# A change to a kernel

A Trainium2 kernel in Tile. Each change is traced through the code before it is run; then its result is given, and at the end why.

## The inputs

From the reference program:

~~~python
D_MODEL = 1024
BATCH = 1
SEQ = 1024
DEPTH = 1
GRID_W = 64
CTX_LEN = 256
MLSTM_HEADS = 4
MLSTM_DH = 128
MLSTM_W = MLSTM_HEADS * MLSTM_DH
MLSTM_CHUNK = 64
QK_CONV = 3
N_GATES = 4 * MLSTM_HEADS
ATTN_HEADS = 8
KV_HEADS = 2
ATTN_DH = 64
ATTN_W = ATTN_HEADS * ATTN_DH
KV_W = KV_HEADS * ATTN_DH
GQA_GROUP = ATTN_HEADS // KV_HEADS
WINDOW = 128
ATTN_BLOCK = 128
ROPE_BASE = 10000.0
ROPE_AXIS_PAIRS = ATTN_DH // 4
MIX_W = MLSTM_W + ATTN_W
IN_SPLITS = (2 * MLSTM_W, 3 * MLSTM_W, 4 * MLSTM_W, 4 * MLSTM_W + N_GATES,
             4 * MLSTM_W + N_GATES + ATTN_W, 4 * MLSTM_W + N_GATES + ATTN_W + KV_W)
IN_COLS = 4 * MLSTM_W + N_GATES + ATTN_W + 2 * KV_W
D_FF = 2816
FFN_CONV = 3
EPS = 1e-6
POOL_WINDOWS = (2, 4, 8, 16)
POOL_GROUP = D_MODEL // 8
POOL_WIDTH = len(POOL_WINDOWS) * POOL_GROUP
DIL_PAIRS = ((128, 1), (512, 4), (2048, 16))
DIL_HEADS_PER_GROUP = 4
DIL_HEADS = len(DIL_PAIRS) * DIL_HEADS_PER_GROUP
DIL_HEAD_DIM = 64
REL_BUCKETS = 32
def setup_inputs(seed=0):
    out = dict(first_inputs(seed))
    for name, value in second_inputs(seed + 1).items():
        if name != "x":
            out[name + "_2"] = value
    return out
def setup_inputs(seed=0):
    import zlib
    import numpy as np
    out = dict(_drawn_inputs(seed))
    spreads = {}
    factors = {'ctx': 2.746,
     'norm_mix': 8.0,
     'norm_ffn': 7.132,
     'qk_conv_b': 64.0,
     'mlstm_norm': 8.0,
     'attn_sink': 8.0,
     'ffn_conv_b': 8.0,
     'attn_norm_g_2': 4.157,
     'pool_scale_2': 6.547,
     's5_a_re_2': 64.0,
     's5_a_im_2': 28.352,
     's5_log_dt_2': 30.144,
     's5_b_re_2': 40.448,
     's5_b_im_2': 39.688,
     's5_c_re_2': 40.776,
     's5_c_im_2': 39.776,
     'ffn_norm_g_2': 13.094,
     'final_norm_g_2': 8.019,
     'rel_bias_2': 3.092}
    for name, (base, spread) in spreads.items():
        noise = np.random.default_rng([zlib.crc32(name.encode()), seed]).standard_normal(out[name].shape)
        drawn = base * np.exp(spread * noise) if base else spread * noise
        out[name] = jnp.asarray(drawn.astype(out[name].dtype))
    for name, factor in factors.items():
        out[name] = (out[name] * factor).astype(out[name].dtype)
    return out
~~~

## The kernel

This version passes the check below. Parts that the changes do not touch are left out, as marked.

~~~python
import math
from contextlib import ExitStack
import numpy as np
import concourse.bass as bass
import concourse.tile as tile
from concourse import mybir
F32 = mybir.dt.float32
F32R = mybir.dt.float32r
BF16 = mybir.dt.bfloat16
AF = mybir.ActivationFunctionType
ALU = mybir.AluOpType
AX = mybir.AxisListType
PSUM = bass.MemoryType.PSUM
DRAM = bass.MemoryType.DRAM
P = 128
D = 1024
T = 1024
HT = 512
KC = D // P
SLOT = 8 * 129
NCTX = 256
EPS = 1e-6
NEG = -1e30
TWO_PI_PARTS = (6.28125, float(np.float32(0.0019353071)) , 2 * math.pi - 6.28125 - float(np.float32(0.0019353071)))
LN2_PARTS = (0.693359375, -2.12194440e-4)
PIECES1 = (5, 5, 4, 4, 4)
def fm(w):
    k, m = w.shape
    return np.ascontiguousarray(
        w.reshape(k // P, P, m // P, P).transpose(2, 1, 0, 3).reshape(m // P, P, k)
    )
def cols(v):
    return np.ascontiguousarray(v.reshape(-1, P).T)
CONST_W = {}
def const_f32():
    parts = []
    idx = np.arange(P)
    ident = np.eye(P)
    parts.append(("ident", ident))
    parts.append(("nident", -ident))
    parts.append(("rev", ident[::-1]))
    parts.append(("triu", (idx[:, None] <= idx[None, :]) * 1.0))
    parts.append(("tril", (idx[:, None] >= idx[None, :]) * 1.0))
    q, c = idx[:, None], idx[None, :]
    z = np.zeros((P, P))
    prev = np.where(c >= q, 0.0, NEG)
    nxt = np.where(c <= q, 0.0, NEG)
    parts.append(("wmask", np.concatenate([z, z, prev, z, nxt], 1)))
    p = np.arange(P)
    d_, i_, h_ = p // 64, (p % 64) // 4, p % 4
    parts.append(("sel8", (d_ * 4 + h_)[:, None] == np.arange(8)[None, :]))
    parts.append(("oh16", i_[:, None] == np.arange(16)[None, :]))
    selt = np.zeros((P, P))
# ... lines 54 to 65 left out
CONST = const_f32()
# ... lines 67 to 75 left out
        ax, half, i = d // 32, (d % 32) // 16, d % 16
# ... lines 77 to 107 left out
def layout(i):
    A = {}
# ... lines 110 to 117 left out
    W = 512
# ... lines 119 to 133 left out
    A["small"] = np.ascontiguousarray(
        np.concatenate(
            [
                cols(i["norm_mix"][0]),
                cols(i["norm_ffn"][0]),
                cols(i["final_norm"]),
                cols(cw[0]),
                cols(cw[1]),
# ... lines 142 to 161 left out
    o1, o2, o3 = 512, 512 + 3 * 768, 512 + 3 * 768 + 1536
    A["w_sbqk"] = fm(w2[:, o2 : o2 + 1024])
    A["w_sbv"] = np.ascontiguousarray(w2[:, o2 + 1024 : o3].reshape(KC, P, 512))
    wd = w2[:, o1:o2].reshape(D, 3, 3, 256)
    A["w_dqk"] = np.concatenate([fm(wd[:, :2, g].reshape(D, 512)) for g in range(3)], 0)
# ... lines 167 to 197 left out
SM = {}
_o = 0
for _n, _w in (
    ("norm_mix", 8),
    ("norm_ffn", 8),
    ("final_norm", 8),
    ("cw0", 8),
    ("cw1", 8),
# ... lines 206 to 215 left out
class Kern:
    def __init__(self, ctx, tc, A, OUT, dbg):
        self.ctx, self.tc, self.nc, self.A, self.OUT, self.dbg = ctx, tc, tc.nc, A, OUT, dbg
        self.n = 0
        pool = lambda name, bufs, **k: ctx.enter_context(tc.tile_pool(name=name, bufs=bufs, **k))
        self.cp = pool("cp", 1)
        self.wp = pool("wp", 2)
        self.s4 = pool("s4", 31)
        self.sm = pool("sm", 3)
        self.mm = pool("mm", 2, space=PSUM)
        self.ax = pool("ax", 4, space=PSUM)
        self.dp = pool("dp", 1, space=DRAM)
    def nm(self, s):
        self.n += 1
        return f"{s}_{self.n}"
    def big(self, name="t", dt=F32):
        return self.slot(name, dt)[:, 0:T]
    def slot(self, name="t", dt=F32):
        return self.s4.tile([P, SLOT], dt, tag="s4", name=self.nm(name))
    def small(self, w, name="c", bufs=None):
        return self.sm.tile([P, w], F32, tag=f"sm{w}", name=self.nm(name), bufs=bufs or 4)
    def pmm(self):
        return self.mm.tile([P, T], F32, tag="mm", name=self.nm("mm"))
    def pax(self, w=512):
        return self.ax.tile([P, w], F32, tag="ax", name=self.nm("ax"))
    def c(self, name):
        o, w = CONST_W[name]
        return self.const[:, o : o + w]
    def smc(self, name, j):
        o, w = SM[name]
        return self.smalls[:, o + j : o + j + 1]
    def fill(self):
        if self.todo:
            b, m = self.todo.pop(0)
            self.gd[b, m] = self.spill("gd", self.gate(b, m))
    def setup(self):
        self.gd, self.todo = {}, [(b, m) for b in range(4) for m in range(KC)]
        nc, cp, A = self.nc, self.cp, self.A
# ... lines 254 to 256 left out
        self.const = cp.tile([P, CONST.shape[1]], F32, name="const")
        nc.sync.dma_start(self.const, A["const"])
        n = A["small"].shape[1]
        self.smalls = cp.tile([P, n], F32, name="smalls")
        nc.sync.dma_start(self.smalls, A["small"])
        self.ones = cp.tile([P, P], F32, name="ones")
        nc.vector.memset(self.ones, 1.0)
        self.identb = cp.tile([P, P], BF16, name="identb")
        nc.vector.tensor_copy(self.identb, self.c("ident"))
    def load_w(self, src, kw):
        nc = self.nc
        w = self.wp.tile([P, kw], F32, tag="w", name=self.nm("w"), bufs=3)
        nc.sync.dma_start(w, src)
        hi = self.wp.tile([P, kw], F32R, tag="wh", name=self.nm("wh"))
        lo = self.wp.tile([P, kw], F32R, tag="wl", name=self.nm("wl"))
        nc.scalar.activation(hi, w, AF.Copy)
        nc.vector.tensor_tensor(lo, w, hi.bitcast(F32), ALU.subtract)
        return hi, lo
    def gemm(self, hi, lo, targets, first=True, last=True, k0=0):
        nc = self.nc
        n = len(targets[0][1])
        for k in range(n):
            wh = hi[:, (k0 + k) * P : (k0 + k + 1) * P]
            wl = lo[:, (k0 + k) * P : (k0 + k + 1) * P]
            s = first and k == 0
            e = last and k == n - 1
            for ps, xh, xl in targets:
                nc.tensor.matmul(ps, lhsT=wh, rhs=xh[k], start=s, stop=False)
            for ps, xh, xl in targets:
                nc.tensor.matmul(ps, lhsT=wh, rhs=xl[k], start=False, stop=False)
            for ps, xh, xl in targets:
                nc.tensor.matmul(ps, lhsT=wl, rhs=xh[k], start=False, stop=e)
    def halves(self, ts):
        return [[t[:, h * HT : (h + 1) * HT] for t in ts] for h in range(2)]
    def xtargets(self, ps, xh, xl):
        return [(ps[:, h * HT : (h + 1) * HT], xh[h], xl[h]) for h in range(2)]
    def half_tiles(self, n, name, dt=F32R):
        out = []
        for k in range(0, n, 2):
            t = self.big(name, dt)
            out += [t[:, 0:HT], t[:, HT:T]]
        return out[:n]
    def split(self, src, hi, lo, scale=None):
        nc = self.nc
        if scale is None:
            nc.scalar.activation(hi, src, AF.Copy)
            nc.vector.tensor_tensor(lo, src, hi.bitcast(F32), ALU.subtract)
        else:
            nc.scalar.activation(hi, src, AF.Copy, scale=scale)
            nc.vector.scalar_tensor_tensor(lo, src, scale, hi.bitcast(F32), ALU.mult, ALU.subtract)
    def rsqrt(self, y, v, w):
        nc = self.nc
        I32 = mybir.dt.int32
        g = self.sm.tile([P, w], I32, tag=f"smi{w}", name=self.nm("rg"))
# ... lines 311 to 315 left out
        for _ in range(3):
            nc.vector.tensor_tensor(t, y, y, ALU.mult)
            nc.vector.tensor_tensor(t, t, hv, ALU.mult)
            nc.vector.scalar_tensor_tensor(y, t, 1.5, y, ALU.add, ALU.mult)
    def sumsq(self, acc, x, first, g=None, eng=None):
        nc = self.nc
        kw = {} if g is None else {"scale": g}
        if first:
            nc.scalar.activation(acc, x, AF.Square, **kw)
        else:
            sq = self.big("sq")[:, : x.shape[-1]]
            nc.scalar.activation(sq, x, AF.Square, **kw)
            (eng or nc.vector).tensor_tensor(acc, acc, sq, ALU.add)
    def colsum(self, acc):
        nc = self.nc
        nb = acc.shape[-1] // P
        ps = self.pax(2 * nb)
        for b in range(nb):
            nc.tensor.matmul(ps[:, 2 * b : 2 * b + 2], lhsT=acc[:, b * P : (b + 1) * P], rhs=self.ones[:, 0:2], start=True, stop=True)
        return ps[:, 0 : 2 * nb : 2]
    def bcast(self, out, y):
        nc = self.nc
        nb = out.shape[-1] // P
        ps = self.pax()
        for b in range(nb):
            nc.tensor.matmul(ps[:, b * P : (b + 1) * P], lhsT=y[:, b : b + 1].to_broadcast([P, P]), rhs=self.c("ident"), start=True, stop=True)
        nc.scalar.activation(out, ps[:, : nb * P], AF.Copy)
    def rstd(self, out, acc):
        nc = self.nc
        nb = acc.shape[-1] // P
        v, y = self.small(nb, "v"), self.small(nb, "y")
        nc.vector.tensor_scalar(v, self.colsum(acc), 1.0 / D, EPS, ALU.mult, ALU.add)
        self.rsqrt(y, v, nb)
        self.bcast(out, y)
    def rstd_twice(self, out1, out2, acc, accg):
        nc = self.nc
        nb = acc.shape[-1] // P
        v, r1, r2, w = (self.small(nb, n) for n in ("v", "r1", "r2", "w"))
        cg = self.colsum(accg)
        nc.vector.tensor_scalar(v, self.colsum(acc), 1.0 / D, EPS, ALU.mult, ALU.add)
        self.rsqrt(r1, v, nb)
        nc.vector.tensor_tensor(w, r1, r1, ALU.mult)
        nc.vector.tensor_tensor(w, cg, w, ALU.mult)
        nc.vector.tensor_scalar(w, w, 1.0 / D, EPS, ALU.mult, ALU.add)
        self.rsqrt(r2, w, nb)
        nc.vector.tensor_tensor(r2, r2, r1, ALU.mult)
        self.bcast(out2, r2)
        self.bcast(out1, r1)
    def norm_split(self, x, r, g, s, hi, lo, eng=None):
        nc = self.nc
        w = x.shape[-1]
        t = self.big("nt")[:, :w]
        if s is None:
            nc.vector.scalar_tensor_tensor(t, x, g, r, ALU.mult, ALU.mult)
        else:
            (eng or nc.vector).tensor_tensor(t, x, r, ALU.mult)
            nc.scalar.activation(t, t, AF.Identity, scale=g, bias=s)
        nc.scalar.activation(hi, t, AF.Copy)
        nc.vector.tensor_tensor(lo, t, hi.bitcast(F32), ALU.subtract)
    def dump(self, name, ap):
        if self.dbg and name in self.dbg:
            self.nc.sync.dma_start(self.dbg[name], ap)
    def ada_setup(self, pp, n):
        nc, A = self.nc, self.A
        t = pp.tile([P, D], F32, name="csil") if n == "c" else pp.tile([P, T], F32, tag="wtl", name=self.nm("csil"), bufs=4)
        nc.sync.dma_start(t, A[n][0].partition_broadcast(P))
        nc.scalar.activation(t, t, AF.Silu)
        return t
    def ada_cols(self, mt, c, out, pool=None):
        nc = self.nc
        b = self.badaT[:, mt : mt + 1]
        if pool:
            w, s = pool.tile([P, D], F32, tag="wtl", name=self.nm("wa"), bufs=4), self.small(1, "ac")
            nc.sync.dma_start(w, self.A["w_ada"][mt])
            nc.gpsimd.tensor_tensor(w, w, c, ALU.mult)
            nc.scalar.activation(w, w, AF.Copy, accum_out=s)
            nc.gpsimd.tensor_tensor(out[:, mt : mt + 1], s, b, ALU.add)
        else:
            w = self.wp.tile([P, D], F32, tag="w", name=self.nm("wa"), bufs=3)
            nc.sync.dma_start(w, self.A["w_ada"][mt])
            junk = self.sm.tile([P, D], BF16, tag="junk", name=self.nm("junk"), bufs=1)
            nc.vector.tensor_tensor_reduce(junk, w, c, 1.0, b, ALU.mult, ALU.add, out[:, mt : mt + 1])
    def block1_mix(self):
        nc, tc, A = self.nc, self.tc, self.A
        ex = ExitStack()
        ep = ex.enter_context(tc.tile_pool(name="b1", bufs=1))
        ex2 = ExitStack()
        pp = ex2.enter_context(tc.tile_pool(name="b1p", bufs=1))
        self.badaT = self.cp.tile([P, 48], F32, name="badaT")
        self.adaT = self.cp.tile([P, 48], F32, name="adaT")
        self.adaC = self.cp.tile([P, 16], F32, name="adaC")
        gmix = lambda t, k: nc.vector.tensor_tensor(t[:, 8 + k : 9 + k], t[:, 8 + k : 9 + k], self.smc("norm_mix", k), ALU.mult)
        csil = self.ada_setup(pp, "c")
        xs = [self.big("x") for _ in range(KC)]
        acc, rx = self.big("acc"), self.big("rx")
        halves = [slice(h * HT, (h + 1) * HT) for h in range(2)]
        load = lambda k, sl: nc.sync.dma_start(xs[k][:, sl], A["xT"][k * P : (k + 1) * P, sl])
        for k in range(KC):
            last = load(k, halves[0])
        after = ExitStack()
        after.enter_context(tc.issue_after(last.ins))
        self.setup()
        for h, sl in enumerate(halves):
# ... lines 419 to 445 left out
        def project(m, ch=None, cl=None):
            hi, lo = ready.pop(m, None) or self.load_w(A["w_fm1"][m], D)
            ps = self.pmm()
            tg = self.xtargets(ps, hh2, hl2)
            pc = None
            if ch:
                pc = self.pax()[:, :NCTX]
                tg.append((pc, ch, cl))
            self.gemm(hi, lo, tg)
            return ps, pc
        def rope(ps):
            s, r = self.big("ro"), self.big("rot")
            nc.vector.stream_shuffle(r, ps, mask=[(j + 16) % 32 for j in range(32)])
            nc.vector.tensor_tensor(s, ps, cos, ALU.mult)
            nc.vector.tensor_tensor(r, r, sin, ALU.mult)
            nc.vector.tensor_tensor(s, s, r, ALU.add)
            return s
        def silu_conv(y, ps, w, j):
            self.conv3(y, ps, w, "cw", "cb", j)
            nc.scalar.activation(y, y, AF.Silu)
# ... lines 466 to 498 left out
        kc0 = ep.tile([P, NCTX], F32, name="kc0")
        kc1 = ep.tile([P, NCTX], F32, name="kc1")
        nc.gpsimd.memset(kc0, 0.0)
        nc.gpsimd.memset(kc1, 0.0)
        ps, pc = project(16, ch, cl)
# ... lines 504 to 506 left out
        gb = ep.tile([P, 16], F32, name="gb")
        nc.sync.dma_start(gb, A["gate_b"][0].partition_broadcast(P))
        G = ep.tile([P, 2, 2, 16, 4], F32, name="G")
# ... lines 510 to 515 left out
        for c0, cw, per in ((384, 272, 3), (0, 384, 2)):
            wth, wtl = [], []
            for k0 in range(0, KC, per):
                nk = min(per, KC - k0)
                w = self.wp.tile([P, nk * cw], F32, tag="w", name=self.nm("wt"), bufs=3)
                nc.sync.dma_start(w.rearrange("p (k c) -> p k c", k=nk), A["w_tm"][k0 : k0 + nk, :, c0 : c0 + cw].rearrange("k p c -> p k c"))
                hi, lo = self.slot("wth", F32R)[:, : nk * cw], pp.tile([P, T], F32R, tag="wtl", name=self.nm("wtl"), bufs=4)[:, : nk * cw]
# ... lines 523 to 525 left out
            for b in range(10):
# ... lines 527 to 540 left out
                v = ep.tile([P, P], F32, tag="va", name=self.nm("va"), bufs=10)
# ... lines 542 to 553 left out
        for h in range(4):
            for m in (h, 4 + h):
# ... lines 556 to 560 left out
                if m < 4:
                    y = ep.tile([P, NCTX], F32, tag="kc", name=self.nm("kc"), bufs=4)
# ... lines 563 to 570 left out
        mp = ex.enter_context(tc.tile_pool(name="b1m", bufs=1))
# ... lines 572 to 577 left out
        xs = [self.big("x") for _ in range(KC)]
        def out(m, h):
            x = xs[m][:, h * HT : (h + 1) * HT]
            nc.sync.dma_start(x, A["xT"][m * P : (m + 1) * P, h * HT : (h + 1) * HT])
            hi, lo = self.load_w(A["w_out"][m], D)
            ps = self.pmm()[:, 0:HT]
            self.gemm(hi, lo, [(ps, yh[h], yl[h])])
            nc.vector.scalar_tensor_tensor(x, ps, self.adaT[:, 16 + m : 17 + m], x, ALU.mult, ALU.add)
        hh, hl = self.finish(xs, out, lambda k: (self.adaT[:, 32 + k : 33 + k], self.adaT[:, 24 + k : 25 + k]))
# ... lines 587 to 590 left out
    def finish(self, xs, out, gain):
        acc, r = self.big("acc"), self.big("r")
        hh, hl = [], []
        def norm(k, h):
            sl = slice(h * HT, (h + 1) * HT)
            g, s = gain(k)
            self.norm_split(xs[k][:, sl], r[:, sl], g, s, hh[h][k], hl[h][k])
        for h in range(2):
            sl = slice(h * HT, (h + 1) * HT)
            for m in range(KC):
                out(m, h)
                self.sumsq(acc[:, sl], xs[m][:, sl], m == 0)
                if h == 1:
                    norm(m, 0)
            hh.append(self.half_tiles(KC, "hh"))
            hl.append(self.half_tiles(KC, "hl"))
            self.rstd(r[:, sl], acc[:, sl])
        for k in range(KC):
            norm(k, 1)
# ... lines 610 to 626 left out
    def window(self, ep, qd, kd, kc0, kc1, va):
        nc, A = self.nc, self.A
        ID = self.c("ident")
# ... lines 630 to 639 left out
        sink = ep.tile([P, 8], F32, name="sink")
# ... lines 641 to 644 left out
        def scores(n, v):
            lo_, hi_ = span(n)
            nk = 2 + hi_ - lo_
            W = nk * P
# ... lines 649 to 651 left out
            for j in range(4):
                ps = self.pmm()
                nc.tensor.matmul(ps[:, 0:256], lhsT=q[j][:, tq], rhs=kc[v], start=True, stop=True)
                nc.tensor.matmul(ps[:, 256:512], lhsT=q[j][:, tq], rhs=kx[v][:, lo_ * P : (lo_ + 2) * P], start=True, stop=True)
                if nk == 5:
                    nc.tensor.matmul(ps[:, 512:640], lhsT=q[j][:, tq], rhs=kx[v][:, (lo_ + 2) * P : hi_ * P], start=True, stop=True)
                if (2 * n + v) % 2:
                    s = self.wp.tile([P, D], F32, tag=("w", "w", "wh", "wl")[j], name=self.nm("ws"), bufs=3 if j < 2 else 2)
                else:
                    s = ep.tile([P, 640], F32, tag="ws", name=self.nm("ws"), bufs=4)
# ... lines 662 to 674 left out
            for j in range(4):
                nc.scalar.activation(ss[j][:, :W], ss[j][:, :W], AF.Exp, scale=0.125, bias=nm[:, j : j + 1], accum_out=den[:, j : j + 1])
            nc.vector.tensor_tensor(den, den, es, ALU.add)
            nc.vector.reciprocal(den, den)
# ... lines 679 to 681 left out
        def values(n, v, ss):
# ... lines 683 to 686 left out
            for k in range(nk):
# ... lines 688 to 690 left out
                t = self.sm.tile([P, 512], F32, tag="it", name=self.nm("pt"), bufs=2)
                if k % 2:
                    nc.vector.tensor_copy(t, pt)
                else:
                    nc.scalar.activation(t, pt, AF.Copy)
                vb = va[k] if k < 2 else va[2 + lo_ + k - 2]
                nc.tensor.matmul(pv[hp, :], lhsT=vb[:, hp], rhs=t, start=k == 0, stop=k == nk - 1)
            for j in range(4):
                nc.scalar.activation(q[j][hp, n * P : (n + 1) * P], pv[hp, j * P : (j + 1) * P], AF.Copy)
        ss = scores(*units[0])
        for i, u in enumerate(units):
# ... lines 702 to 706 left out
    def gtile(self, fp, j):
        if j < 3:
            return fp.tile([P, T], F32R, tag="g", name=self.nm("g"), bufs=6)
        return self.big("g", F32R)
    def conv3(self, y, ps, w, wn, bn, j):
        nc = self.nc
        nc.scalar.activation(y[:, :w], ps[:, :w], AF.Identity, scale=self.smc(wn + "1", j), bias=self.smc(bn, j))
        nc.vector.scalar_tensor_tensor(y[:, 1:w], ps[:, 0 : w - 1], self.smc(wn + "0", j), y[:, 1:w], ALU.mult, ALU.add)
        nc.vector.scalar_tensor_tensor(y[:, 0 : w - 1], ps[:, 1:w], self.smc(wn + "2", j), y[:, 0 : w - 1], ALU.mult, ALU.add)
    def mlstm(self, ep, km, kc, qm, vx, so, G):
        nc = self.nc
        ID, ones = self.c("ident"), self.ones
        t128 = lambda n: ep.tile([P, P], F32, tag="t_" + n, name=self.nm(n))
# ... lines 720 to 733 left out
        R = self.pax(256)
# ... lines 735 to 757 left out
        M = t128("M")
# ... lines 759 to 767 left out
        nc.vector.tensor_tensor(emt, cums, q[:, 0:128], ALU.add)
        nc.scalar.activation(emt, emt, AF.Exp, scale=-1.0)
        nc.vector.tensor_copy(m0b, q[:, 128:256])
        nc.vector.tensor_tensor(wst, b, q[:, 256:384], ALU.subtract)
# ... lines 772 to 776 left out
        for n in ("mfwd", "mbwd"):
            mk = ep.tile([P, P], BF16, tag=n, name=self.nm(n))
# ... lines 779 to 785 left out
        for h in range(4):
# ... lines 787 to 795 left out
            for d in range(2):
                t = self.big("kw").rearrange("p (n e) -> p n e", n=8)
                tc_ = ep.tile([P, 2, P], F32, tag="kwc", name=self.nm("kwc"), bufs=2)
                kw.append([tc_[:, n, :] for n in range(2)] + [t[:, n, :] for n in range(8)])
            for g in range(3):
                nn = 4 if g < 2 else 2
                for d in range(2):
                    for n in range(g * 4, g * 4 + nn):
# ... lines 804 to 811 left out
                        else:
                            nc.scalar.activation(kw[d][n], src, AF.Copy, scale=wst[:, c : c + 1])
            yield
            st = []
            for d in range(2):
                S = self.slot("st").rearrange("p (n e) -> p n e", n=8)
                prev = None
                for i0 in range(0, 9, 3):
# ... lines 820 to 824 left out
                    for i in range(i0, i0 + 3):
                        o = (i - i0) * 129
                        c = col(d, i, h)
                        if i == 0:
                            dst = ep.tile([P, 129], F32, tag="st0", name=self.nm("st0"), bufs=2)
# ... lines 830 to 836 left out
            PT, QI = [], []
# ... lines 838 to 840 left out
            for half in range(2):
# ... lines 842 to 845 left out
                for d in range(2):
# ... lines 847 to 857 left out
                    it = self.sm.tile([P, 512], F32, tag="it", name=self.nm("it"), bufs=2)
                    dt = self.sm.tile([P, 512], F32, tag="dt", name=self.nm("dt"), bufs=2)
# ... lines 860 to 910 left out
            for half in range(2):
# ... lines 912 to 915 left out
                sl = slice(half * 512, half * 512 + 512)
                nc.vector.scalar_tensor_tensor(sg[:, sl], pt, self.smc("mlstm_norm", h), sg[:, sl], ALU.mult, ALU.mult)
            yield sg
    def block1_ffn(self, xs, hh, hl):
        nc, tc, A = self.nc, self.tc, self.A
        with tc.tile_pool(name="f1", bufs=1) as fp:
            tmp = lambda n: fp.tile([P, T], F32, tag="tmp", name=self.nm(n), bufs=2)
            cw = fp.tile([P, 4 * 22], F32, name="fcw")
            nc.sync.dma_start(cw, A["ffn_conv"])
            j0 = 0
            for pn in PIECES1:
                gh, gl = [], []
                for j in range(j0, j0 + pn):
                    hi, lo = self.load_w(A["w_up"][j], D)
                    pa = self.pmm()
                    self.gemm(hi, lo, self.xtargets(pa, hh, hl))
                    hi, lo = self.load_w(A["w_up"][22 + j], D)
                    pv = self.pmm()
                    self.gemm(hi, lo, self.xtargets(pv, hh, hl))
                    y = tmp("y")
                    c = lambda i: cw[:, i * 22 + j : i * 22 + j + 1]
                    nc.scalar.activation(y, pa, AF.Identity, scale=c(1), bias=c(3))
                    nc.vector.scalar_tensor_tensor(y[:, 1:T], pa[:, 0 : T - 1], c(0), y[:, 1:T], ALU.mult, ALU.add)
                    nc.vector.scalar_tensor_tensor(y[:, 0 : T - 1], pa[:, 1:T], c(2), y[:, 0 : T - 1], ALU.mult, ALU.add)
                    nc.scalar.activation(y, y, AF.Gelu_apprx_tanh)
                    nc.vector.tensor_tensor(y, y, pv, ALU.mult)
                    hi, lo = self.gtile(fp, j - j0), self.gtile(fp, j - j0)
                    self.split(y, hi, lo)
                    gh.append(hi)
                    gl.append(lo)
                gh, gl = self.halves(gh), self.halves(gl)
                if j0 + pn == 22:
                    break
                for m in range(KC):
                    hi, lo = self.load_w(A["w_down"][m, :, j0 * P : (j0 + pn) * P], pn * P)
                    ps = self.pmm()
                    self.gemm(hi, lo, self.xtargets(ps, gh, gl))
                    nc.vector.scalar_tensor_tensor(xs[m], ps, self.adaT[:, 40 + m : 41 + m], xs[m], ALU.mult, ALU.add)
                j0 += pn
            def out(m, h):
                hi, lo = self.load_w(A["w_down"][m, :, j0 * P : 22 * P], pn * P)
                ps = self.pmm()[:, 0:HT]
                self.gemm(hi, lo, [(ps, gh[h], gl[h])])
                x = xs[m][:, h * HT : (h + 1) * HT]
                nc.vector.scalar_tensor_tensor(x, ps, self.adaT[:, 40 + m : 41 + m], x, ALU.mult, ALU.add)
            self.block2_norm(xs, out)
    def block2_norm(self, xs, out):
        nc, A = self.nc, self.A
        gg = self.cp.tile([P, 8], F32, name="gg")
        nc.vector.tensor_tensor(gg, self.smalls[:, SM["final_norm"][0] : SM["final_norm"][0] + 8], self.smalls[:, SM["attn_norm"][0] : SM["attn_norm"][0] + 8], ALU.mult)
        acc, accg, r1, r2 = (self.big(n) for n in ("acc", "accg", "r1", "r2"))
        self.xh = [self.big("xh", F32R) for _ in range(KC)]
        self.xl = [self.big("xl", F32R) for _ in range(KC)]
        self.xd = [self.dp.tile([P, T], F32, name=self.nm("xd"), tag=f"xd{k}") for k in range(KC)]
        def norm(k, h):
            sl = slice(h * HT, (h + 1) * HT)
            self.norm_split(xs[k][:, sl], r2[:, sl], gg[:, k : k + 1], None, self.xh[k][:, sl], self.xl[k][:, sl])
        for h in range(2):
            sl = slice(h * HT, (h + 1) * HT)
            for m in range(KC):
                out(m, h)
                self.sumsq(acc[:, sl], xs[m][:, sl], m == 0)
                self.sumsq(accg[:, sl], xs[m][:, sl], m == 0, g=self.smc("final_norm", m))
                if h == 1:
                    norm(m, 0)
            self.rstd_twice(r1[:, sl], r2[:, sl], acc[:, sl], accg[:, sl])
        for k in range(KC):
            norm(k, 1)
        self.xh2, self.xl2 = self.halves(self.xh), self.halves(self.xl)
        for k in range(KC):
            self.dump(f"x2{k}", xs[k])
            nc.vector.scalar_tensor_tensor(xs[k], xs[k], self.smc("final_norm", k), r1, ALU.mult, ALU.mult)
            nc.sync.dma_start(self.xd[k], xs[k])
            self.dump(f"xb{k}", xs[k])
            if self.dbg and "xn0" in self.dbg:
                self.dump(f"xn{k}", self.xh[k].bitcast(F32))
    def tm_weights(self, src, cw):
        nc = self.nc
        wh, wl = [], []
        per = T // cw
        for k0 in range(0, KC, per):
            w = self.wp.tile([P, T], F32, tag="w", name=self.nm("wt"), bufs=3)
            nc.sync.dma_start(w.rearrange("p (k c) -> p k c", k=per), src[k0 : k0 + per].rearrange("k p c -> p k c"))
            hi, lo = self.big("wth", F32R), self.big("wtl", F32R)
            self.split(w, hi, lo)
            wh += [hi[:, j * cw : (j + 1) * cw] for j in range(per)]
            wl += [lo[:, j * cw : (j + 1) * cw] for j in range(per)]
        return wh, wl
    def tm_gemm(self, ps, tok, wh, wl):
        nc = self.nc
        for k in range(KC):
            a, b = tok(self.xh[k]), tok(self.xl[k])
            nc.tensor.matmul(ps, lhsT=a, rhs=wh[k], start=k == 0, stop=False)
            nc.tensor.matmul(ps, lhsT=a, rhs=wl[k], start=False, stop=False)
            nc.tensor.matmul(ps, lhsT=b, rhs=wh[k], start=False, stop=k == KC - 1)
    def spill(self, name, t):
        d = self.dp.tile([P, T], F32, name=self.nm(name), tag=self.nm(name))
        self.nc.sync.dma_start(d, t)
        return d
    def stick(self):
        nc, tc, A = self.nc, self.tc, self.A
        out = []
        with tc.tile_pool(name="sb", bufs=1) as fp:
            half = lambda n, b=2: fp.tile([P, 512], F32, tag=n, name=self.nm(n), bufs=b)
            ntril, nones = fp.tile([P, P], F32, name="ntril"), fp.tile([P, P], F32, name="nones")
            nc.vector.tensor_scalar(ntril, self.c("tril"), -1.0, None, ALU.mult)
            nc.vector.memset(nones, -1.0)
            m01 = fp.tile([P, P], F32, name="m01")
            nc.vector.tensor_tensor(m01, self.ones, self.c("tril"), ALU.subtract)
            mneg = fp.tile([P, P], BF16, name="mneg")
            nc.vector.tensor_scalar(mneg, self.c("tril"), NEG, None, ALU.mult)
            wh, wl = self.tm_weights(A["w_sbv"], 512)
            vs = []
            for b in range(8):
                if b % 2 == 0:
                    vt = self.big("vs")
                ps = self.pax()
                self.tm_gemm(ps, lambda x: x[:, b * P : (b + 1) * P], wh, wl)
                v = vt[:, (b % 2) * 512 : (b % 2 + 1) * 512]
                nc.scalar.activation(v, ps, AF.Copy)
                vs.append(v)
            qk = []
            for h in range(4):
                r = []
                for m in (h, 4 + h):
                    hi, lo = self.load_w(A["w_sbqk"][m], D)
                    ps = self.pmm()
                    self.gemm(hi, lo, self.xtargets(ps, self.xh2, self.xl2))
                    t = self.big("sqk")
                    if m < 4:
                        last = nc.scalar.activation(t, ps, AF.Copy, scale=128 ** -0.5)
                    else:
                        nc.vector.tensor_copy(t, ps)
                    r.append(t)
                qk.append(r)
            with tc.issue_after(last.ins):
                pre = nc.scalar.preload_act_table_set("natural_log_exp_and_others")
            for h in range(4):
                q, k = qk[h]
                o = self.big("osb")
                for Q in range(2):
                    po = self.pax()
                    S = half("S")
                    nc.gpsimd.memset(S, 0.0)
                    kb1 = Q * 4 + 3
                    for kb in range(kb1, -1, -1):
                        q0 = max(kb * P, Q * 512)
                        c0 = q0 - Q * 512
                        N = 512 - c0
                        diag = kb >= Q * 4
                        z = self.pax()
                        zz = z[:, :N]
                        nc.tensor.matmul(zz, lhsT=k[:, kb * P : (kb + 1) * P], rhs=q[:, q0 : q0 + N], start=True, stop=False, skip_group_check=True)
                        t, L = half("t"), half("L")
                        with tc.issue_after(pre.ins):
                            nc.scalar.activation(t[:, :N], zz, AF.Abs)
                        nc.scalar.activation(t[:, :N], t[:, :N], AF.Exp, scale=-1.0)
                        nc.scalar.activation(t[:, :N], t[:, :N], AF.Ln, bias=1.0)
                        nc.vector.scalar_tensor_tensor(L[:, :N], zz, 0.0, t[:, :N], ALU.max, ALU.add)
                        if diag:
                            nc.vector.tensor_tensor(L[:, :P], L[:, :P], m01, ALU.mult)
                            nc.tensor.matmul(z[:, :P], lhsT=self.identb, rhs=mneg, start=False, stop=False, skip_group_check=True)
                        nc.tensor.matmul(zz, lhsT=ntril, rhs=L[:, :N], start=False, stop=kb == kb1, skip_group_check=True)
# ... lines 1079 to 1083 left out
                        nc.scalar.activation(w[:, :N], zz, AF.Exp)
                        nc.tensor.matmul(po[:, c0:512], lhsT=vs[kb][:, h * P : (h + 1) * P], rhs=w[:, :N], start=kb == kb1, stop=kb == 0, skip_group_check=True)
                    nc.vector.tensor_copy(o[:, Q * 512 : (Q + 1) * 512], po)
                self.dump(f"ysb{h}", o)
# ... lines 1088 to 1090 left out
    def dilated(self):
        nc, tc, A = self.nc, self.tc, self.A
        ID = self.c("ident")
        out = []
        with tc.tile_pool(name="dl", bufs=1) as fp:
            tab = fp.tile([32, 12], F32, name="tab")
            nc.sync.dma_start(tab, A["rel_bias"])
            seld = fp.tile([32, 264], F32, name="seld")
            nc.sync.dma_start(seld, A["dil_sel"])
            mst = fp.tile([P, 3, 2, 4, 8], F32, name="mst")
            ED = self.dp.tile([12, 384], F32, name=self.nm("ED"), tag="ED")
            SD = self.dp.tile([3, 2, 32, P], F32, name=self.nm("SD"), tag="SD")
            num, stat = [], []
            for g, dil in enumerate((1, 4, 8)):
                oh = fp.tile([32, 384], F32, tag="oh", name=self.nm("oh"))
                ng = fp.tile([4, 384], F32, tag="ng", name=self.nm("ng"))
# ... lines 1107 to 1113 left out
                for h in range(4):
                    hk = fp.tile([P, 256], F32, tag="hk", name=self.nm("hk"), bufs=2)
# ... lines 1116 to 1119 left out
                    t = fp.tile([P, 256], F32, tag="bias", name=self.nm("bias"), bufs=4)
# ... lines 1121 to 1126 left out
                else:
                    nat = lambda x, n: x[:, n:T:8]
                wh, wl = self.tm_weights(A["w_dv"][g], 256)
                vs = []
                for b in range(8):
                    if b % 4 == 0:
                        vt = self.big("vd")
                    ps = self.pax(256)
                    self.tm_gemm(ps, lambda x: nat(x, b), wh, wl)
                    v = vt[:, (b % 4) * 256 : (b % 4 + 1) * 256]
                    nc.scalar.activation(v, ps, AF.Copy)
                    vs.append(v)
                q, k = [], []
                for m in range(4):
                    hi, lo = self.load_w(A["w_dqk"][4 * g + m], D)
                    ps = self.pmm()
                    self.gemm(hi, lo, self.xtargets(ps, self.xh2, self.xl2))
                    pv = ps.rearrange("p (l s) -> p l s", s=dil)
                    if m < 2:
                        t = self.big("dq")
                        nc.scalar.activation(t.rearrange("p (s l) -> p l s", s=dil), pv, AF.Copy, scale=0.125)
                        q.append(t)
                    else:
                        kk = []
                        for r in range(2):
# ... lines 1152 to 1154 left out
                            if r:
                                nc.scalar.activation(t.rearrange("p (s l) -> p l s", s=dil)[sl], pv[sl], AF.Copy)
                            else:
                                nc.vector.tensor_copy(t.rearrange("p (s l) -> p l s", s=dil)[sl], pv[sl])
# ... lines 1159 to 1161 left out
                for n in range(8):
                    prev = n > 0 if g == 0 else (n % 2 == 1 if g == 1 else False)
                    k0, c0 = ((n - 1) * P, 0) if prev else (n * P, P)
                    W = 256 - c0
                    sl = slice(n * P, (n + 1) * P)
                    s4 = fp.tile([P, 4, 256], F32, tag="ds", name=self.nm("ds"), bufs=2)
# ... lines 1168 to 1183 left out
                    for c in range(c0, 256, P):
# ... lines 1185 to 1187 left out
                        t = self.sm.tile([P, 512], F32, tag="it" if c else "dt", name=self.nm("dpt"), bufs=2)
                        if c:
                            nc.scalar.activation(t, pp, AF.Copy)
                        else:
                            nc.vector.tensor_copy(t, pp)
                        pt.append(t)
                    pv = self.pax(256)
                    for h in range(4):
                        o = pv[64 * (h % 2) : 64 * (h % 2) + 64, (h // 2) * P : (h // 2 + 1) * P]
                        for i, t in enumerate(pt):
                            vb = vs[n - len(pt) + 1 + i]
                            nc.tensor.matmul(o, lhsT=vb[:, 64 * h : 64 * h + 64], rhs=t[:, h * P : (h + 1) * P], start=i == 0, stop=i == len(pt) - 1)
                    for j in range(2):
                        if j:
                            nc.scalar.activation(nat(nt[j], n), pv[:, P : 2 * P], AF.Copy)
                        else:
                            nc.vector.tensor_copy(nat(nt[j], n), pv[:, 0:P])
# ... lines 1205 to 1210 left out
                st = fp.tile([32, 256], F32, tag="st", name=self.nm("st"), bufs=3)
                if g == 0:
                    nc.vector.tensor_copy(st, pt[0:32, :])
                else:
                    s0 = fp.tile([32, 256], F32, tag="st0", name=self.nm("st0"), bufs=1)
# ... lines 1216 to 1225 left out
            t32 = lambda n: fp.tile([32, P], F32, tag="c_" + n, name=self.nm(n))
            M = t32("M")
# ... lines 1228 to 1242 left out
            for g in range(3):
                nc.vector.tensor_tensor(es[g], es[g], den, ALU.mult)
                E = self.big("E")[0:32, :]
# ... lines 1246 to 1249 left out
            for j in range(2):
                y = None
                for g in range(3):
                    ps = self.pmm()
                    for c in range(2):
                        nc.tensor.matmul(ps[:, c * 512 : (c + 1) * 512], lhsT=seld[:, j * P : (j + 1) * P], rhs=ex[g][:, c * 512 : (c + 1) * 512], start=True, stop=True)
# ... lines 1256 to 1262 left out
    def s5(self):
        nc, tc, A = self.nc, self.tc, self.A
        ID = self.c("ident")
        V, G = nc.vector, nc.gpsimd
        out = []
        with tc.tile_pool(name="s5", bufs=1) as fp:
            t32 = lambda n: fp.tile([P, 32], F32, tag="p_" + n, name=self.nm(n))
            pa = fp.tile([P, 65], F32, name="pa")
            nc.sync.dma_start(pa, A["s5_a"])
            are, aim, sgn = pa[:, 0:32], pa[:, 32:64], pa[:, 64:65]
            swp = fp.tile([P, P], F32, name="swp")
# ... lines 1274 to 1281 left out
            for c in LN2_PARTS:
                V.scalar_tensor_tensor(dt, k, -c, dt, ALU.mult, ALU.add)
            nc.scalar.activation(t, dt, AF.Tanh, scale=0.5)
            V.tensor_scalar(u, t, -1.0, 1.0, ALU.mult, ALU.add)
            V.reciprocal(u, u)
            V.scalar_tensor_tensor(dt, t, 1.0, u, ALU.add, ALU.mult)
            ki = fp.tile([P, 32], mybir.dt.int32, name="ki")
# ... lines 1289 to 1298 left out
            sh, ch = t32("sh"), t32("ch")
            nc.scalar.activation(sh, be, AF.Sin, scale=0.5)
            V.scalar_tensor_tensor(t, be, -1.0, be, ALU.mult, ALU.max)
            V.tensor_scalar(t, t, -0.5, math.pi / 2, ALU.mult, ALU.add)
# ... lines 1303 to 1310 left out
            V.scalar_tensor_tensor(xn, al, -1.0, al, ALU.mult, ALU.min)
            nc.scalar.activation(t, xn, AF.Tanh, scale=0.5)
            V.tensor_scalar(u, t, -1.0, 1.0, ALU.mult, ALU.add)
            V.reciprocal(u, u)
# ... lines 1315 to 1347 left out
            pw = lambda n: fp.tile([P, 32, 9], F32, name=n)
# ... lines 1349 to 1372 left out
            B = self.slot("B")[:, 0:1024].rearrange("p (v g c) -> p v g c", v=2, g=32)
            C = self.slot("C")[:, 0:1024].rearrange("p (v g c) -> p v g c", v=2, g=32)
# ... lines 1375 to 1385 left out
            X = [self.big("X").rearrange("p (g k c) -> p g k c", g=8, k=8) for _ in range(4)]
            wh, wl = self.tm_weights(A["w_s5"], 512)
            for tau in range(8):
                ps = self.pax()
                self.tm_gemm(ps, lambda x: x[:, tau:T:8], wh, wl)
                for q in range(4):
                    nc.scalar.activation(X[q][:, :, tau, :], ps[:, q * P : (q + 1) * P].rearrange("p (g c) -> p g c", g=8), AF.Copy)
            db = self.big("db")[:, 0:512]
            nc.sync.dma_start(db, A["s5_d"][0].partition_broadcast(P))
            KD = self.dp.tile([32, 16, 240], F32, name=self.nm("KD"), tag="KD")
# ... lines 1396 to 1400 left out
            for q in range(4):
                gs = slice(8 * q, 8 * q + 8)
                v8 = lambda x: x.rearrange("p (g c) -> p g c", g=8)
                CL = fp.tile([P, 8, 9, 16], F32, tag="CL", name=self.nm("CL"))
                CT = fp.tile([P, 8, 9, 16], F32, tag="CT", name=self.nm("CT"))
# ... lines 1406 to 1411 left out
                ksb = fp.tile([16, 8, P], F32, tag="ksb", name=self.nm("ksb"))
                for j in range(2):
                    pk = self.pax()
                    for g in range(4):
                        nc.tensor.matmul(pk[0:16, g * P : (g + 1) * P], lhsT=Bb[:, 0, 8 * q + 4 * j + g, :], rhs=CLf[:, 4 * j + g, 0:P], start=True, stop=True)
                    nc.scalar.activation(ksb[:, 4 * j : 4 * j + 4, :].rearrange("p g k -> p (g k)"), pk[0:16, :], AF.Copy)
                nc.sync.dma_start(KD[gs, :, 112:240].rearrange("g c k -> c g k"), ksb)
                TP = v8(self.big("TP"))
# ... lines 1420 to 1423 left out
                BL = self.big("BL").rearrange("p (g k c) -> p g k c", g=8, k=8)
                BT = self.big("BT").rearrange("p (g k c) -> p g k c", g=8, k=8)
# ... lines 1426 to 1431 left out
                RT = v8(self.big("RT"))
                U = v8(self.big("U"))
                for j in range(2):
                    pr, pu = self.pax(), self.pax()
                    for g in range(4):
                        nc.tensor.transpose(pr[:, g * P : (g + 1) * P], BL[:, 4 * j + g].rearrange("p k c -> p (k c)"), ID)
                        nc.tensor.transpose(pu[:, g * P : (g + 1) * P], X[q][:, 4 * j + g].rearrange("p k c -> p (k c)"), ID)
                    nc.scalar.activation(RT[:, 4 * j : 4 * j + 4], pr.rearrange("p (g c) -> p g c", g=4), AF.Copy)
                    V.tensor_copy(U[:, 4 * j : 4 * j + 4], pu.rearrange("p (g c) -> p g c", g=4))
                Ec, Es = v8(self.big("Ec")), v8(self.big("Es"))
                pc, pss, t8 = (fp.tile([P, 8, 1], F32, tag="ph" + n, name=self.nm("ph")) for n in "cst")
# ... lines 1443 to 1467 left out
                for j in range(2):
                    j4 = slice(4 * j, 4 * j + 4)
                    p1, p2 = self.pax(), self.pax()
                    for g in range(4):
                        o = slice(g * P, (g + 1) * P)
                        R = RT[:, 4 * j + g, :]
# ... lines 1474 to 1479 left out
                S = v8(self.big("S"))
# ... lines 1481 to 1483 left out
                H = rt
# ... lines 1485 to 1494 left out
                Y = self.big("Y").rearrange("p (g k c) -> p g k c", g=8, k=8)
# ... lines 1496 to 1535 left out
    def pool(self):
        nc, tc, A = self.nc, self.tc, self.A
        out = []
        with tc.tile_pool(name="po", bufs=1) as fp:
            rec = fp.tile([P, 16], F32, name="rec")
            nc.sync.dma_start(rec, A["pool_rec"])
            wp = fp.tile([P, 4, P], F32, name="pw")
# ... lines 1543 to 1569 left out
    def gate(self, b, m):
        hi, lo = self.load_w(self.A["w_gate"][b, m], D)
        pg = self.pmm()
        self.gemm(hi, lo, self.xtargets(pg, self.xh2, self.xl2))
        g = self.big("g")
        self.nc.scalar.activation(g, pg, AF.Tanh, scale=0.5)
        return g
    def merge(self, ys, gd):
        nc, tc, A = self.nc, self.tc, self.A
        ex = ExitStack()
        fp = ex.enter_context(tc.tile_pool(name="mg", bufs=8))
        mg = []
        for b in range(4):
# ... lines 1583 to 1592 left out
            for m in range(KC):
# ... lines 1594 to 1601 left out
                if b == 0:
                    t = fp.tile([P, T], F32, tag="mg", name=self.nm("mg"))
# ... lines 1604 to 1615 left out
        xs = [self.big("x") for _ in range(KC)]
        def proj(m, h):
            x = xs[m][:, h * HT : (h + 1) * HT]
            nc.sync.dma_start(x, self.xd[m][:, h * HT : (h + 1) * HT])
            hi, lo = self.load_w(A["w_out2"][m], D)
            ps = self.pmm()[:, 0:HT]
            self.gemm(hi, lo, [(ps, mh[h], ml[h])])
            nc.vector.tensor_tensor(x, ps, x, ALU.add)
# ... lines 1624 to 1627 left out
    def block2_ffn(self, xs, hh, hl):
        nc, tc, A = self.nc, self.tc, self.A
        with tc.tile_pool(name="f2", bufs=1) as fp:
            j0 = 0
            for pn in PIECES1:
                gh, gl = [], []
                for j in range(j0, j0 + pn):
# ... lines 1635 to 1640 left out
                    y = fp.tile([P, T], F32, tag="tmp", name=self.nm("y"), bufs=2)
# ... lines 1642 to 1657 left out
            def norm(k, sl):
                x = xs[k][:, sl]
                nc.vector.scalar_tensor_tensor(x, x, self.smc("final_norm_2", k), r[:, sl], ALU.mult, ALU.mult)
                nc.sync.dma_start(self.OUT["outT"][k * P : (k + 1) * P, sl], x)
# ... lines 1662 to 1676 left out
def build(nc, tc, A, OUT, dbg=None):
    with ExitStack() as ctx:
        K = Kern(ctx, tc, A, OUT, dbg)
        K.block1_ffn(*K.block1_mix())
        ys = {}
        ys[2] = K.stick()
        ys[1] = K.dilated()
        ys[3] = K.s5()
        ys[0] = K.pool()
        gd = K.gd
        K.block2_ffn(*K.merge(ys, gd))
def kernel(**inputs):
# ... lines 1689 to 1692 left out
    A, maps = {}, {}
    for n, a in arrays.items():
        maps[f"in_{n}_dram"] = a
        A[n] = nc.dram_tensor(f"in_{n}_dram", a.shape, mybir.dt.from_np(a.dtype), kind="ExternalInput").ap()
    out = nc.dram_tensor("out_0_dram", (D, T), F32, kind="ExternalOutput").ap()
# ... lines 1698 to 1702 left out
~~~

## The check

Each version is built for the chip and then run in the instruction-level simulator with its race detector on. The run must end, and the outputs must be finite and agree with the reference within bounds. A version can fail by a data race, a semaphore race, a deadlock, NaN or inf, wrong values, a read of memory that it has not written, or a refusal by the build. The simulator fills memory that was never written with NaN and refuses most reads of bytes that still belong to an earlier tile. Tile gives a tile its slot at its first write; tiles of one tag take their slots in the order in which the code first writes them, while other ready work may be reordered; a deadlock over slots is found when the kernel is built. The race detector takes semaphore waits and drains, with what follows from them, as order. Queue order serves between TensorE's matmuls and transposes, except in the row-tile case below; on another engine it does not order a compute instruction's write after an earlier compute instruction's read, whatever the distance. It also counts as data races, when nothing orders them, two engines on one PSUM bank and 32-partition quadrant, reads included; two matmuls from different row tiles of one tiling mode into one bank and quadrant; and two Pool instructions in which different Q7 cores both read or both write the same 16 partitions, the cores being counted from each operand's start partition. A wait on an engine's compute instruction covers its earlier compute instructions. Most reads of SBUF or PSUM bytes last written under another tensor's name are refused, padding included.

## Change 1, to the kernel above

~~~diff
--- before.py
+++ after.py
@@ -23,7 +23,7 @@
 NEG = -1e30
 TWO_PI_PARTS = (6.28125, float(np.float32(0.0019353071)) , 2 * math.pi - 6.28125 - float(np.float32(0.0019353071)))
 LN2_PARTS = (0.693359375, -2.12194440e-4)
-PIECES1 = (5, 5, 4, 4, 4)
+PIECES1 = (4, 4, 4, 5, 5)
 def fm(w):
     k, m = w.shape
     return np.ascontiguousarray(
@@ -963,22 +963,23 @@
         nc, A = self.nc, self.A
         gg = self.cp.tile([P, 8], F32, name="gg")
         nc.vector.tensor_tensor(gg, self.smalls[:, SM["final_norm"][0] : SM["final_norm"][0] + 8], self.smalls[:, SM["attn_norm"][0] : SM["attn_norm"][0] + 8], ALU.mult)
-        acc, accg, r1, r2 = (self.big(n) for n in ("acc", "accg", "r1", "r2"))
         self.xh = [self.big("xh", F32R) for _ in range(KC)]
         self.xl = [self.big("xl", F32R) for _ in range(KC)]
         self.xd = [self.dp.tile([P, T], F32, name=self.nm("xd"), tag=f"xd{k}") for k in range(KC)]
+        r1, r2 = self.big("r1"), self.big("r2")
         def norm(k, h):
             sl = slice(h * HT, (h + 1) * HT)
             self.norm_split(xs[k][:, sl], r2[:, sl], gg[:, k : k + 1], None, self.xh[k][:, sl], self.xl[k][:, sl])
         for h in range(2):
             sl = slice(h * HT, (h + 1) * HT)
+            acc = self.big("acc")
             for m in range(KC):
                 out(m, h)
-                self.sumsq(acc[:, sl], xs[m][:, sl], m == 0)
-                self.sumsq(accg[:, sl], xs[m][:, sl], m == 0, g=self.smc("final_norm", m))
+                self.sumsq(acc[:, 0:HT], xs[m][:, sl], m == 0)
+                self.sumsq(acc[:, HT:T], xs[m][:, sl], m == 0, g=self.smc("final_norm", m))
                 if h == 1:
                     norm(m, 0)
-            self.rstd_twice(r1[:, sl], r2[:, sl], acc[:, sl], accg[:, sl])
+            self.rstd_twice(r1[:, sl], r2[:, sl], acc[:, 0:HT], acc[:, HT:T])
         for k in range(KC):
             norm(k, 1)
         self.xh2, self.xl2 = self.halves(self.xh), self.halves(self.xl)
@@ -1024,6 +1025,23 @@
             nc.vector.tensor_tensor(m01, self.ones, self.c("tril"), ALU.subtract)
             mneg = fp.tile([P, P], BF16, name="mneg")
             nc.vector.tensor_scalar(mneg, self.c("tril"), NEG, None, ALU.mult)
+            qk = []
+            def heads(hs):
+                for h in hs:
+                    r = []
+                    for m in (h, 4 + h):
+                        hi, lo = self.load_w(A["w_sbqk"][m], D)
+                        ps = self.pmm()
+                        self.gemm(hi, lo, self.xtargets(ps, self.xh2, self.xl2))
+                        t = self.big("sqk")
+                        if m < 4:
+                            last = nc.scalar.activation(t, ps, AF.Copy, scale=128 ** -0.5)
+                        else:
+                            nc.vector.tensor_copy(t, ps)
+                        r.append(t)
+                    qk.append(r)
+                return last
+            heads([0])
             wh, wl = self.tm_weights(A["w_sbv"], 512)
             vs = []
             for b in range(8):
@@ -1034,20 +1052,7 @@
                 v = vt[:, (b % 2) * 512 : (b % 2 + 1) * 512]
                 nc.scalar.activation(v, ps, AF.Copy)
                 vs.append(v)
-            qk = []
-            for h in range(4):
-                r = []
-                for m in (h, 4 + h):
-                    hi, lo = self.load_w(A["w_sbqk"][m], D)
-                    ps = self.pmm()
-                    self.gemm(hi, lo, self.xtargets(ps, self.xh2, self.xl2))
-                    t = self.big("sqk")
-                    if m < 4:
-                        last = nc.scalar.activation(t, ps, AF.Copy, scale=128 ** -0.5)
-                    else:
-                        nc.vector.tensor_copy(t, ps)
-                    r.append(t)
-                qk.append(r)
+            last = heads([1, 2, 3])
             with tc.issue_after(last.ins):
                 pre = nc.scalar.preload_act_table_set("natural_log_exp_and_others")
             for h in range(4):
~~~

### Trace

1. The diff, in order.
- `PIECES1` becomes (4, 4, 4, 5, 5). This touches `block1_ffn` (tags `g` and `s4`, the `w_down` slices) and `block2_ffn`.
- `block2_norm`: `acc` and `accg` become one `acc` per half h, with the plain sum in columns 0:512 and the gained sum in 512:1024. `r1, r2` are made after `xh`, `xl`. All are tag `s4`, 31 slots.
- `stick`: the q/k projection becomes `heads(hs)`. Head 0 is computed before `tm_weights` and the `vs` loop, heads 1 to 3 after them. Tags `w`, `wh`, `wl`, `mm`, `s4`; also `last`.

2. Piece bounds. The sum is 4+4+4+5+5 = 22. In `block1_ffn`, j0 runs 0, 4, 8, 12, 17. `if j0 + pn == 22: break` fires at 17+5 and at no earlier sum (4, 8, 12, 17). The first `w_down` slice is 0:512, the fourth 1536:2176 (640 wide), and the one in `out` is 2176:2816, 640 wide, with `pn * P` = 640. `gemm` takes n = 5 from `gh[h]`, so `hi` of 640 columns is indexed 0:640. Every j is used once. Only the order of fp32 additions into `xs` changes, which is rounding. The weight tiles of 640 columns fit the shared 1024-column slots.

3. Slots in the pieces. `gtile` gives j < 3 to tag `g`: 3 pairs, 6 buffers, at either pn. The rest go to `s4`: 2 slots at pn = 4, 4 slots at pn = 5. Standing in `s4` are `xs` 8, `hh` 8 (two halves of four tiles) and `hl` 8, so 24. The last piece reaches 28 of 31. Between the two five-wide pieces, the old four are last read in the `w_down` loop, which the code places before the next split writes. No new `g` tile waits on a later reader.

4. Does the longer-lived `g` overfill `block2_norm`? `out` now holds 4 `s4` slots through `out(7, 1)`, not 2. By first writes:
- h = 0: the last `w_up` gemm precedes, so `hh`/`hl` are gone. `xs` 8 + g 4 + `acc` 1 + `sq` 1 = 14. Then `rstd_twice` writes `r2` and `r1`.
- h = 1, m = 0: the first `acc` was last read by the `colsum` matmuls, which come earlier in the code. Live: 8 + 4 + 2 + 1 = 15, plus `sq`; then `nt`, `xh[0]`, `xl[0]` make 18.
- m = 3: 15 + 8 + `nt` = 24 at the end of the norm.
- m = 6: 15 + 14 + `nt` = 30.
- m = 7: `out(7, 1)` reads g with 29 live; `sq` makes 30, or 31 if both `sq` tiles overlap. g is then finished, and `norm(7, 0)` needs 8 + 2 + 1 + 16 + 1 = 28.
Even a lazily released g does not close a cycle, since its readers are earlier than the writes that would wait for it.

5. The old code in the same terms: 8 + 2 + 4 + 14 = 28 before m = 7, and 8 + 2 + 4 + 16 + 1 = 31 if g lingers. The new figure with lingering g is 8 + 4 + 3 + 16 + 1 = 32, one above the pool. Is that a deadlock? The 32nd tile would wait for g, whose last read is a matmul in `out(7, 1)`. That matmul needs `hi`, `lo` of `load_w` and a `mm` slot, none of which depends on `norm(7, 0)`. It runs, g is released, and the wait ends.

6. The packed `acc`. `sumsq(acc[:, 0:HT], ..., m == 0)` writes 0:512 with Square at m = 0. The second call writes 512:1024 with the `final_norm` gain. Later m add `sq[:, :512]` to each. `xs[m][:, sl]` is 512 wide as well, so the shapes agree. `rstd_twice(out1, out2, acc, accg)` receives `acc[:, 0:HT]` and `acc[:, HT:T]` in that order. nb = 4, and `colsum` reads columns b*128 within each 512 view. Both halves are written under this tile's own name before the read, and padding 1024:1032 is not read.

7. Does the second half's `acc` meet the first's readers? `acc = self.big("acc")` is inside the h loop, so it is a new tile. If it lands on the old slot, Tile's slot release orders its first Square after the earlier matmuls. Within one tile, ScalarE Square and VectorE adds are tracked by Tile's access history. No raw access is added.

8. `r1` and `r2`: `norm` reads `r2` from the enclosing function, bound before any call. `norm(m, 0)` reads `r2[:, 0:512]`, written by `bcast` at h = 0. `norm(k, 1)` reads 512:1024, written at h = 1. The last loop reads all of `r1`, whose two halves are both written by then. The later position of the `big` calls does not matter, because slots go by first write: `r2`, `r1` still precede `xh[0]`.

9. `stick`, names. `heads` appends to the closure's `qk`: head 0, then 1, 2, 3, so `q, k = qk[h]` still matches. `last` is local; for each h the first m is h < 4, so it is bound at `return last`. The second call returns head 3's ScalarE copy, a valid object for `last.ins`. `nc`, `A` and `self` are bound, and `self.xh2` was set in `block2_norm`.

10. `stick`, slots. `xh`, `xl` hold 16. Head 0 adds 2, making 18. `tm_weights(…, 512)` has per = 2, four trips of `hi`, `lo`, so 8: 26. `vs` is four `vt` tiles: 30 at b = 6. That is under 31. Are older tiles still in the way? `xs`, `r1` and `nt` have all their readers earlier in the code, so they only delay. After b = 7 the weights go, leaving 22, and heads 1 to 3 add 6 for 28, exactly the old level entering the main loop. The omitted lines there meet the same residents as before.

11. `stick`, PSUM and tables. `mm` is 2 slots of two banks and `ax` 4 of one bank, eight banks in all; a head's `ps` and the `vs` `ps` are different tiles, so two engines do not share a bank through them. Each `gemm` starts with `start=s` true at k = 0 on each 512-column half, each its own bank, so the skill's bank-wide clearing of `has_written` (PSUM page) hits no open group. All ScalarE work moved is `Copy`. `pre` is still ordered after head 3's copy, and `Abs` after `pre`; the head 0 copy and the `vs` copies are traced before `last`.

12. `block2_ffn` also iterates `PIECES1`, with its gtile and last `w_down` lines left out. With `xs` 8, `hh`/`hl` 16 and g 4, the last piece stands at 28; `acc`, `r` and one `sq` would make 31 even if nothing were released. Whether a left-out line of `layout` or `block2_ffn` depends on the old sizes cannot be seen. The printed loop header takes pn from the tuple.

13. Weighing. No fault was met in the printed lines. The riskiest new access is the `s4` demand in `block2_norm` with four `g` slots alive. It is closed by the single per-half `acc` and by `out(m, h)` standing before `norm(m, 0)`, which keeps demand at 31 or less in code order. Next is the 30-slot peak in `stick`. The forecast is a pass, with some doubt left for the unseen `block2_ffn` lines.

Verdict before the run: it passes the check (chance of passing: 88 in 100).

### Result

The version passed the check.

## Why change 1 passed

A near version deadlocked:

~~~text
DeadlockException: Deadlock detected!
Tile S_1852_11235 (needed by I-11236, InstMemset from kernel.py::1060) is waiting for a slot of tag 'S' of pool 'sb' (bufs=2); all of that tag's slots are held by S_1797_11044, S_1815_11110.
Tile ax_1790_10936 (needed by I-10937, InstMatmult from kernel.py::1009) is waiting for a slot of tag 'ax' of pool 'ax' (bufs=4); all of that tag's slots are held by ax_1784_10830, ax_1785_10856, ax_1787_10883, ax_1788_10909.
[cut]
~~~

From that version to this one:

~~~diff
--- before.py
+++ after.py
@@ -1027,17 +1027,20 @@
             nc.vector.tensor_scalar(mneg, self.c("tril"), NEG, None, ALU.mult)
             qk = []
-            for h in range(4):
-                r = []
-                for m in (h, 4 + h):
-                    hi, lo = self.load_w(A["w_sbqk"][m], D)
-                    ps = self.pmm()
-                    self.gemm(hi, lo, self.xtargets(ps, self.xh2, self.xl2))
-                    t = self.big("sqk")
-                    if m < 4:
-                        last = nc.scalar.activation(t, ps, AF.Copy, scale=128 ** -0.5)
-                    else:
-                        nc.vector.tensor_copy(t, ps)
-                    r.append(t)
-                qk.append(r)
+            def heads(hs):
+                for h in hs:
+                    r = []
+                    for m in (h, 4 + h):
+                        hi, lo = self.load_w(A["w_sbqk"][m], D)
+                        ps = self.pmm()
+                        self.gemm(hi, lo, self.xtargets(ps, self.xh2, self.xl2))
+                        t = self.big("sqk")
+                        if m < 4:
+                            last = nc.scalar.activation(t, ps, AF.Copy, scale=128 ** -0.5)
+                        else:
+                            nc.vector.tensor_copy(t, ps)
+                        r.append(t)
+                    qk.append(r)
+                return last
+            heads([0])
             wh, wl = self.tm_weights(A["w_sbv"], 512)
             vs = []
@@ -1050,4 +1053,5 @@
                 nc.scalar.activation(v, ps, AF.Copy)
                 vs.append(v)
+            last = heads([1, 2, 3])
             with tc.issue_after(last.ins):
                 pre = nc.scalar.preload_act_table_set("natural_log_exp_and_others")
~~~

The fragile place is the `s4` pool of 31 slots in `stick`. `xh` and `xl` hold 16 throughout. Each head adds two `sqk` tiles, whose readers in the attention loop follow the `vs` loop. In the near version `for h in range(4)` stood before `tm_weights`: 16 + 8 = 24, and the eight `wth`/`wtl` tiles make 32. The last weight tile would need a slot while all 31 are held by tiles whose remaining readers come later. The four `vs` tiles would raise demand to 36.

In this version `heads([0])` puts only two there: 16 + 2 + 8 + 4 = 30. `last = heads([1, 2, 3])` then adds six after the weights' last reads, giving 28. The original kernel had no head first, so 16 + 8 + 4 = 28, and again 28 after the projections.

The message shows the secondary waits: an `ax` tile for a matmul at kernel.py::1009 with four `ax` tiles held, and `S_1852_11235` waiting on `S`. The `s4` wait is not in the printed part. Likely the `vs` accumulations or their copies could not finish, so `ax` stayed full, while the `S` memsets ran ahead. The rule comes from the check's text: a slot is taken at first write, in code order within a tag. The count comes from the code. The near version gave no program.

On a chip. No chip run of this version is shown, and a pass in the simulator leaves that open.

The trace in hindsight. The forecast was right. Step 10 decided it: 18, 26, 30, then 28, all of which recount correctly against 31 slots. Step 13 ranked `block2_norm` above it, but the near run broke with that function unchanged between the two versions.

Step 4 is false at h = 1, m = 0 in "plus `sq`": `sumsq` with `first` true writes Square straight into `acc` and makes no `sq`, so the demand there is 15 and then 18 with `nt`, `xh[0]` and `xl[0]`.

Step 12 rested on left-out lines of `block2_ffn`. The pass settles that the build found no slot deadlock there and that the new pieces gave values within bounds.

To carry over. When a projection is moved ahead of a weight load that shares its slot tag, add the tiles that live past the load to the weights and their outputs, in first-write order, and compare the peak with the pool's slots.
